# A change to a kernel

A Trainium2 kernel in Tile for eight cores. Each change is traced through the code before it is run; then its result is given, and at the end why.

## The inputs

From the reference program:

~~~python
D_MODEL = 1024
BATCH = 1
SEQ = 1024
DEPTH = 1
CHUNK = 64
D_MIX = D_MODEL
GDN_HEADS = 4
GDN_HEAD_DIM = 128
GDN_WIDTH = GDN_HEADS * GDN_HEAD_DIM
SC_WIDTH = D_MIX - GDN_WIDTH
SC_GROUPS = 8
GDN_CONV = 4
SC_CONV = 3
D_FF = -(-8 * D_MODEL // (3 * 256)) * 256
RMS_EPS = 1e-6
L2_EPS = 1e-6
Q_OFF = 0
K_OFF = GDN_WIDTH
V_OFF = 2 * GDN_WIDTH
Z_OFF = 3 * GDN_WIDTH
A_OFF = 4 * GDN_WIDTH
BETA_OFF = A_OFF + GDN_HEADS
SCB_OFF = BETA_OFF + GDN_HEADS
SCC_OFF = SCB_OFF + SC_WIDTH
SCH_OFF = SCC_OFF + SC_WIDTH
D_IN = SCH_OFF + SC_WIDTH
kernel_name = "hybrid_gdn_shortconv_adaln_block"
_drawn_inputs = setup_float32
def setup_float32(seed: int = 0) -> dict:
    key = jax.random.key(0)
    ks = jax.random.split(key, 20)
    f32 = jnp.float32
    nrm = lambda k, shape, scale: jax.random.normal(k, shape, f32) * scale
    dt = jnp.exp(jax.random.uniform(ks[8], (DEPTH, GDN_HEADS), f32, math.log(1e-3), math.log(1e-1)))
    return {
        "x": nrm(ks[0], (BATCH, SEQ, D_MODEL), 1.0),
        "c": nrm(ks[1], (BATCH, D_MODEL), 1.0),
        "w_ada": nrm(ks[2], (DEPTH, D_MODEL, 6 * D_MODEL), 0.5 * D_MODEL ** -0.5),
        "b_ada": nrm(ks[3], (DEPTH, 6 * D_MODEL), 0.02),
        "norm1_w": 1.0 + nrm(ks[4], (DEPTH, D_MODEL), 0.02),
        "w_in": nrm(ks[5], (DEPTH, D_MODEL, D_IN), D_MODEL ** -0.5),
        "conv_qkv_w": nrm(ks[6], (DEPTH, GDN_CONV, 3 * GDN_WIDTH), GDN_CONV ** -0.5),
        "A_log": jnp.log(jax.random.uniform(ks[7], (DEPTH, GDN_HEADS), f32, 1.0, 16.0)),
        "dt_bias": dt + jnp.log(-jnp.expm1(-dt)),
        "gdn_norm_w": 1.0 + nrm(ks[9], (DEPTH, GDN_HEAD_DIM), 0.02),
        "conv_short_w": nrm(ks[10], (DEPTH, SC_CONV, SC_WIDTH), SC_CONV ** -0.5),
        "w_out": nrm(ks[11], (DEPTH, D_MIX, D_MODEL), D_MIX ** -0.5),
        "norm2_w": 1.0 + nrm(ks[12], (DEPTH, D_MODEL), 0.02),
        "w_gate": nrm(ks[13], (DEPTH, D_MODEL, D_FF), D_MODEL ** -0.5),
        "w_up": nrm(ks[14], (DEPTH, D_MODEL, D_FF), D_MODEL ** -0.5),
        "w_down": nrm(ks[15], (DEPTH, D_FF, D_MODEL), D_FF ** -0.5),
        "norm_f_w": 1.0 + nrm(ks[16], (D_MODEL,), 0.02),
    }
def setup_float32(seed=0):
    import zlib
    import numpy as np
    out = dict(_drawn_inputs(seed))
    spreads = {}
    factors = {'norm1_w': 5.691, 'gdn_norm_w': 64.0, 'norm2_w': 53.549, 'norm_f_w': 8.744}
    for name, (base, spread) in spreads.items():
        noise = np.random.default_rng([zlib.crc32(name.encode()), seed]).standard_normal(out[name].shape)
        drawn = base * np.exp(spread * noise) if base else spread * noise
        out[name] = __import__('jax').numpy.asarray(drawn.astype(out[name].dtype))
    for name, factor in factors.items():
        out[name] = (out[name] * factor).astype(out[name].dtype)
    return out
def setup_inputs():
    return {k: jnp.asarray(v).astype(jnp.bfloat16) for k, v in setup_float32(0).items()}
~~~

## The kernel

This version passes the check below.

~~~python
import numpy as np
import ml_dtypes
import concourse.bass as bass
from concourse import mybir
ACT = mybir.ActivationFunctionType
ALU = mybir.AluOpType
AX = mybir.AxisListType
BF = mybir.dt.bfloat16
F32 = mybir.dt.float32
P = 128
LEVELS = (1, 2, 4, 8, 16, 32, 64)
def input_shard_spec():
    eight = ("core_a", "core_b", "hbm")
    return {"w_ada": (None, eight, None), "c": (None, eight)}
def _constants():
    i = np.arange(P)
    r, c = i[:, None], i[None, :]
    upper = (r <= c).astype(np.float32)
    mats = [
        (r == c).astype(np.float32),
        upper,
        -upper,
        np.where(c >= r, 0.0, -1e30),
        np.where(r > c, 0.0, -1e30),
    ]
    for s in LEVELS:
        same = (r // (2 * s)) == (c // (2 * s))
        mats.append((same & (r % (2 * s) >= s) & (c % (2 * s) < s)).astype(np.float32))
    return np.concatenate(mats, axis=1).astype(ml_dtypes.bfloat16)
def kernel(tc, ins, outs):
    nc = tc.nc
    V, S, G, T = nc.vector, nc.scalar, nc.gpsimd, nc.tensor
    groups = [list(range(8))]
    with tc.sbuf_pool(name="sb", bufs=1) as sb, tc.sbuf_pool(name="wst", bufs=1) as wst, \
            tc.psum_pool(name="ps", bufs=1) as pp:
        def ps(shape, dt=F32):
            return pp.tile(shape, dt, name="g", tag="g", bufs=4)
        def bank(tag, shape, dt=F32):
            return pp.tile(shape, dt, name=tag, tag=tag, bufs=1)
        bulk = []
        def load(out, in_, after=None, depth=3):
            d = nc.sync.dma_start(out=out, in_=in_)
            for prev in ([bulk[-depth]] if len(bulk) >= depth else []) + ([after] if after is not None else []):
                tc.add_manual_dep(
                    d.ins, prev.ins.name,
                    mybir.DependencyInfo(mybir.DependencyClass.Sync, mybir.DependencyReason.DATA),
                    reason="bounded DMA queue",
                )
            bulk.append(d)
            return d
        S.preload_act_table_set("natural_log_exp_and_others")
        const_np = _constants()
        ncm = const_np.shape[1]
        cdram = nc.inline_tensor(const_np, name="cmats")
        cm = sb.tile([P, ncm], BF, name="cm")
        wa = wst.tile([P, 2048], BF, name="wa")
        nc.sync.dma_start(out=wa[:], in_=ins["w_ada"][0, :, 0:2048])
        ccol = sb.tile([P, 1], BF, name="ccol")
        S.dma_start(out=ccol[:], in_=ins["c"][0, :].rearrange("(p o) -> p o", o=1))
        S.dma_start(out=cm[:, 0:P], in_=cdram[:, 0:P])
        pid = nc.sync.partition_id()
        xt = sb.tile([P, 1024], BF, name="xt")
        nc.sync.dma_start(out=xt[:], in_=ins["x"][0, bass.ds(pid * P, P), :])
        xh = sb.tile([4, 1024], BF, name="xh")
        nc.sync.dma_start(out=xh[:], in_=ins["x"][0, bass.ds(((pid + 7) & 7) * P + 124, 4), :])
        par = sb.tile([P, P], BF, name="par")
        V.memset(par[:], 0.0)
        row = lambda ap: ap.rearrange("(r f) -> r f", f=P)
        S.dma_start(out=par[0:48, :], in_=row(ins["b_ada"][0]))
        S.dma_start(out=par[48:56, :], in_=row(ins["norm1_w"][0]))
        S.dma_start(out=par[64:112, :], in_=row(ins["conv_qkv_w"][0].rearrange("j n -> (j n)")))
        G.dma_start(out=par[56:64, :], in_=row(ins["norm2_w"][0]))
        G.dma_start(out=par[112:124, :], in_=row(ins["conv_short_w"][0].rearrange("j n -> (j n)")))
        G.dma_start(out=par[124:125, :], in_=ins["gdn_norm_w"][0:1, :])
        dta = sb.tile([P, 8], BF, name="dta")
        G.dma_start(out=dta[:, 0:4], in_=ins["dt_bias"][0:1, :].to_broadcast([P, 4]))
        G.dma_start(out=dta[:, 4:8], in_=ins["A_log"][0:1, :].to_broadcast([P, 4]))
        mask_dram = nc.inline_tensor(
            np.array([[0.0]] + [[1.0]] * 7, dtype=np.float32), name="hmask")
        hm = sb.tile([P, 1], F32, name="hm")
        nc.sync.dma_start(out=hm[:], in_=mask_dram[bass.ds(pid, 1), :].to_broadcast([P, 1]))
        win = ins["w_in"][0].rearrange("(k p) n -> p k n", p=P)
        wab = sb.tile([P, 8, 8], BF, name="wab")
        nc.sync.dma_start(out=wab[:], in_=win[:, :, 2048:2056])
        def wtile():
            return wst.tile([P, 8, 512], BF, name="win", tag="win", bufs=10)
        def load_win(c0, after=None):
            t = wtile()
            load(t[:, 0:4, :], win[:, 0:4, c0:c0 + 512], after)
            load(t[:, 4:8, :], win[:, 4:8, c0:c0 + 512], after)
            return t
        ones = sb.tile([P, P], BF, name="ones")
        V.memset(ones[:], 1.0)
        nones = sb.tile([P, P], BF, name="nones")
        V.memset(nones[:], -1.0)
        o128 = sb.tile([P, P], BF, name="o128")
        V.memset(o128[:], 1.0 / 128)
        o1024 = sb.tile([P, P], BF, name="o1024")
        V.memset(o1024[:], 1.0 / 1024)
        ceps = sb.tile([P, P], BF, name="ceps")
        V.memset(ceps[:], 2.0 ** -13)
        eps6 = sb.tile([P, 1], F32, name="eps6")
        V.memset(eps6[:], 1e-6)
        epsq = sb.tile([P, 1], F32, name="epsq")
        V.memset(epsq[:], 128e-12)
        mhalf = sb.tile([P, 4], F32, name="mhalf")
        V.memset(mhalf[:], -0.5)
        Q = sb.tile([P, 6, 2, 2, P], BF, name="Q", tag="big6")
        V.memset(Q[:], 0.0)
        Sl = sb.tile([P, 8, 64], BF, name="Sl")
        V.memset(Sl[:, 0, :], 0.0)
        def bc_h(m, n=4):
            return m.unsqueeze(1).to_broadcast([P, n, P])
        dump = bank("q1", [P, 4, P])
        def warm(n):
            for _ in range(n):
                T.matmul(dump[:], ones[:], bc_h(nones[:]), start=True, stop=True, skip_group_check=True)
        warm(7)
        ident = cm[:, 0:P]
        Um = cm[:, P:2 * P]
        nU = cm[:, 2 * P:3 * P]
        maskT = cm[:, 3 * P:4 * P]
        maskS = cm[:, 4 * P:5 * P]
        lvl = {s: cm[:, (5 + i) * P:(6 + i) * P] for i, s in enumerate(LEVELS)}
        ce = sb.tile([P, 1], F32, name="ce")
        S.activation(ce[:], ccol[:], ACT.Exp, scale=-1.0)
        V.tensor_scalar(ce[:], ce[:], 1.0, None, ALU.add)
        V.reciprocal(ce[:], ce[:])
        cact = sb.tile([P, 1], BF, name="cact")
        V.tensor_tensor(cact[:], ccol[:], ce[:], ALU.mult)
        def ada_send(pa, n, nm):
            st = sb.tile([P, n], F32, name=nm + "s")
            cp = V.tensor_copy(st[:], pa[:])
            al = sb.tile([P, 8, n], F32, name=nm + "a")
            with tc.collective(replica_groups=groups, shared_outs=[al[:]], sems=1) as cc:
                (rv,) = cc.sems
                inc = cc.remote_dma_broadcast_einops(al[:], st[:], remote_sem=rv, repeat="R p f -> S p R f")
                cc.wait_inc(rv, inc, acquire=[al[:]])
            return al, cp
        pa1 = ps([P, 16])
        for j in range(16):
            T.matmul(pa1[:, j:j + 1], wa[:, j * P:(j + 1) * P], cact[:], start=True, stop=True)
        al1, cp1 = ada_send(pa1, 16, "m1")
        w_k = load_win(512)
        load(cm[:, P:ncm], cdram[:, P:ncm], after=cp1)
        w_v = load_win(1024)
        w_q = load_win(0)
        wa2 = wtile()[:].rearrange("p k n -> p (k n)")
        load(wa2, ins["w_ada"][0, :, 2048:6144])
        w_z = load_win(1536)
        w_sc = load_win(2056 + 512)
        w_sh = load_win(2056 + 1024)
        w_sb = load_win(2056)
        nf = sb.tile([P, 1024], BF, name="nf")
        load(nf[:], ins["norm_f_w"].rearrange("(o n) -> o n", o=1).to_broadcast([P, 1024]))
        wo = [wtile(), wtile()]
        woutv = ins["w_out"][0].rearrange("(k p) n -> p k n", p=P)
        for hf in range(2):
            for kh in (1, 0):
                load(wo[hf][:, 4 * kh:4 * kh + 4, :], woutv[:, 4 * kh:4 * kh + 4, hf * 512:(hf + 1) * 512])
        scr = sb.tile([P, 1024], BF, name="scr")
        ssx = sb.tile([P, 2], F32, name="ssx")
        S.activation(scr[0:4, :], xh[:], ACT.Square, accum_out=ssx[0:4, 1:2])
        S.activation(scr[:], xt[:], ACT.Square, accum_out=ssx[:, 0:1])
        rsx = sb.tile([P, 2], F32, name="rsx")
        for i, n in ((1, 4), (0, P)):
            S.activation(rsx[0:n, i:i + 1], ssx[0:n, i:i + 1], ACT.Ln, scale=1.0 / 1024, bias=eps6[0:n])
            S.activation(rsx[0:n, i:i + 1], rsx[0:n, i:i + 1], ACT.Exp, scale=-0.5)
        nea = sb.tile([P, 4], F32, name="nea")
        S.activation(nea[:], dta[:, 4:8], ACT.Exp)
        pp_ = ps([P, P], BF)
        T.transpose(pp_[:], par[:], ident)
        parT = sb.tile([P, P], F32, name="parT")
        V.tensor_copy(parT[:], pp_[:])
        tap = sb.tile([P, 48], F32, name="tap")
        V.tensor_scalar(tap[:], parT[:, 64:112], 0.5, None, ALU.mult)
        warm(4)
        dgq = sb.tile([P, 3, 16, P], BF, name="dgq", tag="big12")
        dgs = sb.tile([P, 12, P], BF, name="dgs")
        def diag(gi, j, i, eng=V):
            c = j * 12 + gi * 4 + i
            if eng is S:
                S.activation(dgq[:, gi, j * 4 + i, :], ident, ACT.Copy, scale=tap[:, c:c + 1])
            else:
                eng.tensor_scalar(dgq[:, gi, j * 4 + i, :], ident, tap[:, c:c + 1], None, ALU.mult)
        xn = sb.tile([P, 1024], BF, name="xn", tag="n2")
        V.tensor_scalar(xh[:], xh[:], rsx[0:4, 1:2], None, ALU.mult)
        V.tensor_scalar(xn[:], xt[:], rsx[:, 0:1], None, ALU.mult)
        pt = [ps([P, 4, 132], BF) for _ in range(2)]
        for k in range(8):
            T.transpose(pt[k // 4][:, k % 4, 0:4], xh[:, k * P:(k + 1) * P], cm[0:4, 0:4])
        for k in range(8):
            T.transpose(pt[k // 4][:, k % 4, 4:132], xn[:, k * P:(k + 1) * P], ident)
        warm(5)
        for j in range(4):
            for i in range(4):
                diag(1, j, i)
        for j in range(4):
            for i in range(4):
                diag(2, j, i, G)
        mod1 = sb.tile([P, 16], F32, name="mod1")
        V.tensor_reduce(out=mod1[:], in_=al1[:].rearrange("p r f -> p f r"), op=ALU.add, axis=AX.X)
        V.tensor_tensor(mod1[:], mod1[:], parT[:, 0:16], ALU.add)
        G1 = sb.tile([P, 8], F32, name="G1")
        V.scalar_tensor_tensor(G1[:], mod1[:, 8:16], 1.0, parT[:, 48:56], ALU.add, ALU.mult)
        hT = sb.tile([P, 8, 132], BF, name="hT")
        for k in (0, 4, 1, 5, 2, 6, 3, 7):
            if k < 4:
                V.tensor_scalar(hT[:, k, :], pt[0][:, k, :], G1[:, k:k + 1], mod1[:, k:k + 1], ALU.mult, ALU.add)
            else:
                S.activation(hT[:, k, :], pt[1][:, k - 4, :], ACT.Identity, scale=G1[:, k:k + 1], bias=mod1[:, k:k + 1])
        V.tensor_scalar(hT[:, :, 0:4], hT[:, :, 0:4], hm[:], None, ALU.mult)
        KO = (0, 4, 1, 5, 2, 6, 3, 7)
        def run(gen):
            for _ in gen:
                pass
        def g_mm(dst, w, i, halo):
            for n, k in enumerate(KO):
                T.matmul(dst, w[:, k, i * P:(i + 1) * P], hT[:, k, 0 if halo else 4:132], start=n == 0, stop=n == 7)
                if n == 3:
                    yield
        def g_proj_halo(w, o):
            for pr in range(2):
                t = ps([P, 2, 132])
                for i in range(2):
                    yield from g_mm(t[:, i, :], w, 2 * pr + i, True)
                    if i == 0:
                        yield
                if pr == 0:
                    S.activation(o[:, 0:2, :], t[:], ACT.Copy)
                else:
                    V.tensor_copy(o[:, 2:4, :], t[:])
                yield
        def g_proj_plain(w, t):
            for i in range(4):
                yield from g_mm(t[:, i, :], w, i, False)
                yield
        def conv_mm(t, psb, gi, i, ti):
            for j in range(4):
                T.matmul(t[:, ti, :], dgq[:, gi, j * 4 + i, :], psb[:, i, 1 + j:129 + j], start=j == 0, stop=j == 3)
        tht = [sb.tile([P, 4, P], F32, name=f"tht{i}") for i in range(2)]
        nth = [0]
        def silu2(o, t, n, scale):
            th = tht[nth[0] % 2]
            nth[0] += 1
            S.activation(th[:, 0:n, :], t, ACT.Tanh, scale=scale)
            V.scalar_tensor_tensor(o, th[:, 0:n, :], 1.0, t, ALU.add, ALU.mult)
        def g_conv_silu(psb, gi, o):
            t = ps([P, 4, P])
            for i in range(4):
                conv_mm(t, psb, gi, i, i)
                yield
            silu2(o[:], t[:], 4, 1.0)
            yield
        pab = bank("q0", [P, 8])
        for n, k in enumerate(KO):
            T.matmul(pab[:], hT[:, k, 4:132], wab[:, k, :], start=n == 0, stop=n == 7)
        ga = sb.tile([P, 4], F32, name="ga")
        V.tensor_tensor(ga[:], pab[:, 0:4], dta[:, 0:4], ALU.add)
        be = sb.tile([P, 4], F32, name="be")
        gm = sb.tile([P, 4], F32, name="gm")
        V.scalar_tensor_tensor(gm[:], ga[:], -1.0, ga[:], ALU.mult, ALU.max)
        S.activation(be[:], pab[:, 4:8], ACT.Exp, scale=-1.0)
        S.activation(gm[:], gm[:], ACT.Exp, scale=-1.0)
        S.activation(gm[:], gm[:], ACT.Ln, bias=1.0)
        S.preload_act_table_set("exp_and_others")
        V.scalar_tensor_tensor(gm[:], ga[:], 0.0, gm[:], ALU.max, ALU.add)
        gf = sb.tile([P, 4], F32, name="gf")
        V.scalar_tensor_tensor(gf[:], gm[:], -1.0, nea[:], ALU.mult, ALU.mult)
        ghl = sb.tile([P, 2, 4], BF, name="ghl")
        V.tensor_copy(ghl[:, 0, :], gf[:])
        V.tensor_tensor(ghl[:, 1, :], gf[:], ghl[:, 0, :], ALU.subtract)
        gU = sb.tile([P, 2, 4, P], BF, name="gU")
        for i in range(2):
            V.tensor_tensor(gU[:, i], bc_h(Um), ghl[:, i, :].unsqueeze(2).to_broadcast([P, 4, P]), ALU.mult)
        pk = sb.tile([P, 4, 132], BF, name="pk")
        run(g_proj_halo(w_k, pk))
        V.tensor_scalar(be[:], be[:], 1.0, None, ALU.add)
        beta = sb.tile([P, 4], F32, name="beta")
        V.reciprocal(beta[:], be[:])
        nbeta = sb.tile([P, 4], F32, name="nbeta")
        V.tensor_scalar(nbeta[:], beta[:], -1.0, None, ALU.mult)
        gb = [ghl[:, i, :].unsqueeze(2).to_broadcast([P, 4, P]) for i in range(2)]
        E = sb.tile([P, 4, P], BF, name="E")
        ET = sb.tile([P, 4, P], BF, name="ET")
        egcb = sb.tile([P, 4, P], BF, name="egcb")
        egct = sb.tile([P, 4], F32, name="egct")
        eglc = sb.tile([P, 4], F32, name="eglc")
        kT = sb.tile([P, 4, P], BF, name="kT")
        ksq = sb.tile([P, 4, P], BF, name="ksq")
        tk = []
        pD = bank("i0", [P, 4, P])
        T.matmul(pD[:], Um, gb[0], start=True, stop=False)
        T.matmul(pD[:], Um, gb[1], start=False, stop=False)
        T.matmul(pD[:], nones[:], gU[:, 0], start=False, stop=False)
        T.matmul(pD[:], nones[:], gU[:, 1], start=False, stop=False)
        T.matmul(pD[:], ident, bc_h(maskS), start=False, stop=True)
        for g in range(2):
            t = ps([P, 2, P])
            for i in range(2):
                conv_mm(t, pk, 1, 2 * g + i, i)
            tk.append(t)
        for g in range(2):
            hs = slice(2 * g, 2 * g + 2)
            silu2(kT[:, hs, :], tk[g][:], 2, 1.0)
            G.tensor_tensor(ksq[:, hs, :], kT[:, hs, :], kT[:, hs, :], ALU.mult)
        S.activation(E[:], pD[:], ACT.Exp)
        pDT = bank("q0", [P, 4, P])
        T.matmul(pDT[:], nU, gb[0], start=True, stop=False)
        T.matmul(pDT[:], nU, gb[1], start=False, stop=False)
        T.matmul(pDT[:], ones[:], gU[:, 0], start=False, stop=False)
        T.matmul(pDT[:], ones[:], gU[:, 1], start=False, stop=False)
        T.matmul(pDT[:], ident, bc_h(maskT), start=False, stop=True)
        pgc = bank("q1", [P, 4])
        T.matmul(pgc[:], Um, ghl[:, 0, :], start=True, stop=False)
        T.matmul(pgc[:], Um, ghl[:, 1, :], start=False, stop=True)
        nar = sb.tile([P, 4], F32, name="nar")
        s1 = sb.tile([P, 4], F32, name="s1")
        rec = sb.tile([P, 4], F32, name="rec")
        X = sb.tile([P, 4, P], BF, name="X")
        Xm = sb.tile([P, 7, 4, P], BF, name="Xm", tag="act7")
        pG, pss = [], []
        for g in range(2):
            t = ps([P, 2, P])
            for hh in range(2):
                h = 2 * g + hh
                T.matmul(t[:, hh, :], kT[:, h, :], kT[:, h, :], start=True, stop=True)
            pG.append(t)
        for g in range(2):
            t = bank(f"i{1 - g}", [P, 2])
            for hh in range(2):
                h = 2 * g + hh
                T.matmul(t[:, hh:hh + 1], ksq[:, h, :], ones[:, 0:1], start=True, stop=True)
            pss.append(t)
        S.activation(ET[:], pDT[:], ACT.Exp)
        S.activation(egct[:], pgc[:], ACT.Exp)
        TW = [sb.tile([P, 2, 2, P], BF, name=f"TW{g}") for g in range(2)]
        for g in range(2):
            hs = slice(2 * g, 2 * g + 2)
            V.tensor_scalar(s1[:, hs], pss[g][:], 1e-6, None, ALU.add)
            V.reciprocal(rec[:, hs], s1[:, hs])
            V.tensor_tensor(nar[:, hs], rec[:, hs], nbeta[:, hs], ALU.mult)
            for hh in range(2):
                h = 2 * g + hh
                V.scalar_tensor_tensor(X[:, h, :], pG[g][:, hh, :], nar[:, h:h + 1], E[:, h, :], ALU.mult, ALU.mult)
            V.tensor_tensor(Xm[:, 0, hs], X[:, hs], bc_h(lvl[1], 2), ALU.mult)
            V.tensor_tensor(Xm[:, 1, hs], X[:, hs], bc_h(lvl[2], 2), ALU.mult)
            V.tensor_tensor(TW[g][:, 0], Xm[:, 0, hs], bc_h(ident, 2), ALU.add)
        fillers = []
        def F(n):
            while n > 0 and fillers:
                try:
                    next(fillers[0])
                    n -= 1
                except StopIteration:
                    fillers.pop(0)
        vT = sb.tile([P, 4, P], BF, name="vT")
        qT = sb.tile([P, 4, P], BF, name="qT")
        pv = sb.tile([P, 4, 132], BF, name="pv")
        pq = sb.tile([P, 4, 132], BF, name="pq")
        ktok = sb.tile([P, 4, P], BF, name="ktok")
        nkw = sb.tile([P, 4, P], BF, name="nkw")
        kd = sb.tile([P, 4, P], BF, name="kd")
        vv = sb.tile([P, 4, P], BF, name="vv")
        narE = sb.tile([P, 4], F32, name="narE")
        br = sb.tile([P, 4], F32, name="br")
        eglI = sb.tile([P, 4, P], BF, name="eglI")
        qsq = sb.tile([P, 4, P], BF, name="qsq")
        qd = sb.tile([P, 4, P], BF, name="qd")
        attn = sb.tile([P, 4, P], BF, name="attn")
        zs = sb.tile([P, 4, P], BF, name="zs")
        yT = sb.tile([P, 8, P], BF, name="yT")
        pc = sb.tile([P, 4, 132], BF, name="pc")
        uc = sb.tile([P, 4, 132], BF, name="uc")
        sbb = sb.tile([P, 4, P], BF, name="sbb")
        xT = sb.tile([P, 8, P], BF, name="xT")
        box = {}
        def f_ktok():
            ptk = ps([P, 4, P], BF)
            for h in range(4):
                T.transpose(ptk[:, h, :], kT[:, h, :], ident)
            S.activation(ktok[:], ptk[:], ACT.Copy)
            yield
            pR = ps([P, 4, P])
            T.matmul(pR[:], ones[:], gU[:, 0], start=True, stop=False)
            T.matmul(pR[:], ones[:], gU[:, 1], start=False, stop=True)
            S.activation(egcb[:], pR[:], ACT.Exp)
            S.activation(eglc[:], pR[:, :, P - 1], ACT.Exp)
            yield
        def f_vv():
            ptv = ps([P, 4, P], BF)
            for h in range(4):
                T.transpose(ptv[:, h, :], vT[:, h, :], ident)
            yield
            V.tensor_tensor(vv[:], ptv[:], br[:].unsqueeze(2).to_broadcast([P, 4, P]), ALU.mult)
            yield
        def f_diagq():
            for j in range(4):
                for i in range(4):
                    diag(0, j, i, V)
                yield
        def f_attn():
            S.activation(qsq[:], qT[:], ACT.Square, scale=1.024)
            V.tensor_tensor(qd[:], qT[:], egcb[:], ALU.mult)
            pKQ = ps([P, 4, P])
            for h in range(4):
                T.matmul(pKQ[:, h, :], kT[:, h, :], qT[:, h, :], start=True, stop=True)
            V.tensor_tensor(attn[:], pKQ[:], ET[:], ALU.mult)
            yield
        def f_ada2():
            pa2 = ps([P, 32])
            for j in range(32):
                T.matmul(pa2[:, j:j + 1], wa2[:, j * P:(j + 1) * P], cact[:], start=True, stop=True)
                if j % 8 == 7:
                    yield
            box["al2"], _ = ada_send(pa2, 32, "m2")
            yield
        def f_z():
            t = ps([P, 4, P])
            yield from g_proj_plain(w_z, t)
            silu2(zs[:], t[:], 4, 0.5)
            V.tensor_scalar(zs[:], zs[:], parT[:, 124:125], 0.5, ALU.mult, ALU.mult)
            yield
        def f_sh():
            for pr in range(2):
                t = ps([P, 2, 132])
                for i in range(2):
                    yield from g_mm(t[:, i, :], w_sh, 2 * pr + i, True)
                    if i == 0:
                        yield
                V.tensor_tensor(uc[:, 2 * pr:2 * pr + 2, :], t[:], pc[:, 2 * pr:2 * pr + 2, :], ALU.mult)
                yield
        def f_sb():
            t = ps([P, 4, P])
            yield from g_proj_plain(w_sb, t)
            S.activation(sbb[:], t[:], ACT.Copy)
            yield
        def f_scconv():
            t = ps([P, 4, P])
            for i in range(4):
                for j in range(3):
                    T.matmul(t[:, i, :], dgs[:, j * 4 + i, :], uc[:, i, 2 + j:130 + j], start=j == 0, stop=j == 2)
                yield
            V.tensor_tensor(yT[:, 4:8, :], t[:], sbb[:], ALU.mult)
            yield
        def f_xT():
            px = ps([P, 8, P], BF)
            for k in range(8):
                T.transpose(px[:, k, :], xt[:, k * P:(k + 1) * P], ident)
                if k % 4 == 3:
                    yield
            S.activation(xT[:], px[:], ACT.Copy)
            yield
        fillers += [g_proj_halo(w_v, pv), g_conv_silu(pv, 2, vT), f_vv(), f_diagq(),
                    g_proj_halo(w_q, pq), g_conv_silu(pq, 0, qT), f_attn(), f_ada2()]
        for g in range(2):
            hs = slice(2 * g, 2 * g + 2)
            q0 = bank(f"q{g}", [P, 2, P])
            for hh in range(2):
                T.matmul(q0[:, hh, :], Xm[:, 0, 2 * g + hh, :], ident, start=True, stop=True)
            V.tensor_tensor(TW[g][:, 1], q0[:], bc_h(ident, 2), ALU.add)
        run(f_ktok())
        for i in range(2, 7):
            G.tensor_tensor(Xm[:, i], X[:], bc_h(lvl[LEVELS[i]]), ALU.mult)
        G.tensor_tensor(br[:], s1[:], mhalf[:], ALU.pow)
        G.tensor_tensor(br[:], br[:], beta[:], ALU.mult)
        G.tensor_tensor(narE[:], nar[:], egct[:], ALU.mult)
        G.tensor_tensor(nkw[:], ktok[:], narE[:].unsqueeze(2).to_broadcast([P, 4, P]), ALU.mult)
        G.tensor_tensor(kd[:], ktok[:], ET[:, :, P - 1:P].to_broadcast([P, 4, P]), ALU.mult)
        G.tensor_tensor(eglI[:], bc_h(ident), eglc[:].unsqueeze(2).to_broadcast([P, 4, P]), ALU.mult)
        qb = [bank(f"q{g}", [P, 128]) for g in range(2)]
        ib = [bank(f"i{g}", [P, 256]) for g in range(2)]
        F(2)
        for li in range(1, 7):
            s = LEVELS[li]
            nb = 64 // s
            half = lambda ap, b: ap.rearrange("p (b t i) -> p b t i", t=2, i=s)[:, :, b, :]
            for g in range(2):
                qp = qb[g][:].rearrange("p (h b i) -> p h b i", h=2, i=s)
                for hh in range(2):
                    T.matmul(qp[:, hh], Xm[:, li, 2 * g + hh, :], half(TW[g][:, 1, hh, :], 1), start=True, stop=True)
                qall = Q[:, li - 1, g].rearrange("p h c -> p (h c)")
                S.activation(half(qall, 1), qb[g][:].rearrange("p (b i) -> p b i", i=s), ACT.Copy)
            F(2)
            for g in range(2):
                tw = TW[g]
                qs = Q[:, li - 1, g]
                tp = ib[g][:].rearrange("p (t h b i) -> p t h b i", t=2, h=2, i=s)
                if li < 6:
                    for hh in range(2):
                        T.matmul(tp[:, 1, hh], tw[:, 0, hh, :], half(qs[:, hh, :], 1), start=True, stop=True)
                for hh in range(2):
                    T.matmul(tp[:, 0, hh], qs[:, hh, :], half(tw[:, 0, hh, :], 0), start=True, stop=True)
                for t in ((1, 0) if li < 6 else (0,)):
                    dst = half(tw[:, t].rearrange("p h c -> p (h c)"), t)
                    src = ib[g][:, 128 * t:128 + 128 * t].rearrange("p (b i) -> p b i", i=s)
                    V.tensor_tensor(dst, dst, src, ALU.add)
            F(2)
        Pk = sb.tile([P, 4, P], BF, name="Pk")
        for g in range(2):
            t = bank(f"q{g}", [P, 2, P])
            for hh in range(2):
                T.matmul(t[:, hh, :], TW[g][:, 0, hh, :], kd[:, 2 * g + hh, :], start=True, stop=True)
            if g == 0:
                V.tensor_copy(Pk[:, 0:2, :], t[:])
            else:
                S.activation(Pk[:, 2:4, :], t[:], ACT.Copy)
        ABs = sb.tile([P, 4, 2, 192], BF, name="ABs")
        pab_ = [[ps([P, 2, 192]) for e in range(2)] for g in range(2)]
        for g in range(2):
            for e in range(2):
                for hh in range(2):
                    T.matmul(pab_[g][e][:, hh, 0:P], ident, eglI[:, 2 * g + hh, :], start=hh == 0, stop=False, skip_group_check=True)
        for g in range(2):
            for e in range(2):
                for hh in range(2):
                    h = 2 * g + hh
                    T.matmul(pab_[g][e][:, hh, 0:P], nkw[:, h, :], Pk[:, h, :], start=False, stop=False, skip_group_check=True)
                    T.matmul(pab_[g][e][:, hh, P:192], Pk[:, h, :], vv[:, h, 64 * e:64 * e + 64], start=False, stop=hh == 1, skip_group_check=True)
            V.tensor_copy(ABs[:, 2 * g:2 * g + 2, 0, :], pab_[g][0][:])
            S.activation(ABs[:, 2 * g:2 * g + 2, 1, :], pab_[g][1][:], ACT.Copy)
        rx = sb.tile([P, 8, 192], BF, name="rx")
        def a2a(dst, src):
            with tc.collective(replica_groups=groups, shared_outs=[dst], sems=1) as cc:
                (rv,) = cc.sems
                inc = cc.remote_dma_broadcast_einops(dst, src, remote_sem=rv, rearrange="R P S F -> S P R F")
                cc.wait_inc(rv, inc, acquire=[dst])
        a2a(rx[:], ABs[:].rearrange("p h e f -> p (h e) f"))
        for j in range(12):
            G.tensor_scalar(dgs[:, j, :], ident, parT[:, 112 + j:113 + j], None, ALU.mult)
        fillers += [f_z(), g_proj_halo(w_sc, pc), f_sh(), f_sb(), f_scconv()]
        F(1000)
        PA = sb.tile([P, 4, P], BF, name="PA")
        tpa = ps([P, 4, P])
        for h in range(4):
            T.matmul(tpa[:, h, :], TW[h // 2][:, 0, h % 2, :], attn[:, h, :], start=True, stop=True)
        S.activation(PA[:], tpa[:], ACT.Copy)
        run(f_xT())
        oA = sb.tile([P, 4, P], BF, name="oA")
        pOA = ps([P, 4, P])
        for h in range(4):
            T.matmul(pOA[:, h, :], ident, qd[:, h, :], start=True, stop=False)
            T.matmul(pOA[:, h, :], nkw[:, h, :], PA[:, h, :], start=False, stop=True)
        V.tensor_copy(oA[:], pOA[:])
        pO = [bank(f"q{g}", [P, 2, P]) for g in range(2)]
        for g in range(2):
            for hh in range(2):
                T.matmul(pO[g][:, hh, :], vv[:, 2 * g + hh, :], PA[:, 2 * g + hh, :], start=hh == 0, stop=False, skip_group_check=True)
        pW = [bank("i1", [P, 4, P]), ps([P, 4, P])]
        def f_wo():
            for m in range(8):
                for k in range(4, 8):
                    T.matmul(pW[m // 4][:, m % 4, :], wo[m // 4][:, k, (m % 4) * P:(m % 4 + 1) * P], yT[:, k, :],
                             start=(m % 4 == 0 and k == 4), stop=False, skip_group_check=True)
                yield
        fillers.append(f_wo())
        S.preload_act_table_set("natural_log_exp_and_others")
        pS = bank("i0", [P, 64])
        V.tensor_copy(Sl[:, 1, :], rx[:, 0, P:192])
        for j in range(1, 7):
            T.matmul(pS[:], rx[:, j, 0:P], Sl[:, j, :], start=True, stop=True)
            V.tensor_tensor(Sl[:, j + 1, :], pS[:], rx[:, j, P:192], ALU.add)
            F(1)
        Sx = sb.tile([P, 8, 64], BF, name="Sx")
        a2a(Sx[:], Sl[:])
        F(1000)
        Sxh = Sx[:].rearrange("p (h e) c -> p h (e c)", e=2)
        al2 = box["al2"]
        mod2 = sb.tile([P, 32], F32, name="mod2")
        V.tensor_reduce(out=mod2[:], in_=al2[:].rearrange("p r f -> p f r"), op=ALU.add, axis=AX.X)
        V.tensor_tensor(mod2[:], mod2[:], parT[:, 16:48], ALU.add)
        G2 = sb.tile([P, 8], F32, name="G2")
        V.scalar_tensor_tensor(G2[:], mod2[:, 16:24], 1.0, parT[:, 56:64], ALU.add, ALU.mult)
        identf = sb.tile([P, P], F32, name="identf")
        V.tensor_copy(identf[:], ident)
        sqo = sb.tile([P, 4, P], BF, name="sqo")
        rso = sb.tile([P, 4, P], F32, name="rso")
        zr = sb.tile([P, 4, P], BF, name="zr")
        for g in range(2):
            hs = slice(2 * g, 2 * g + 2)
            for hh in range(2):
                T.matmul(pO[g][:, hh, :], Sxh[:, 2 * g + hh, :], oA[:, 2 * g + hh, :], start=False, stop=hh == 1, skip_group_check=True)
            S.activation(sqo[:, hs, :], pO[g][:], ACT.Square)
        for g in range(2):
            hs = slice(2 * g, 2 * g + 2)
            pn = ps([P, 2, P])
            T.matmul(pn[:], ceps[:], qsq[:, hs, :], start=True, stop=False)
            T.matmul(pn[:], o128[:], sqo[:, hs, :], start=False, stop=True)
            S.activation(rso[:, hs, :], pn[:], ACT.Ln, bias=epsq[:])
            S.activation(zr[:, hs, :], rso[:, hs, :], ACT.Exp, scale=-0.5)
            V.tensor_tensor(zr[:, hs, :], zr[:, hs, :], zs[:, hs, :], ALU.mult)
            V.tensor_tensor(yT[:, hs, :], pO[g][:], zr[:, hs, :], ALU.mult)
        x1T = sb.tile([P, 8, P], F32, name="x1T", tag="big6")
        sq2 = sb.tile([P, 8, P], BF, name="sq2")
        pn2 = ps([P, P])
        for hf in range(2):
            for k in range(4):
                for m in range(4 * hf, 4 * hf + 4):
                    T.matmul(pW[hf][:, m % 4, :], wo[hf][:, k, (m % 4) * P:(m % 4 + 1) * P], yT[:, k, :],
                             start=False, stop=(m % 4 == 3 and k == 3), skip_group_check=True)
        for m in range(8):
            V.scalar_tensor_tensor(x1T[:, m, :], pW[m // 4][:, m % 4, :], mod2[:, m:m + 1], xT[:, m, :], ALU.mult, ALU.add)
            S.activation(sq2[:, m, :], x1T[:, m, :], ACT.Square)
            T.matmul(pn2[:], o1024[:], sq2[:, m, :], start=m == 0, stop=m == 7)
        rs2 = sb.tile([P, P], F32, name="rs2")
        S.activation(rs2[:], pn2[:], ACT.Ln, bias=eps6[:])
        S.activation(rs2[:], rs2[:], ACT.Exp, scale=-0.5)
        xh2 = sb.tile([P, 8, P], BF, name="xh2", tag="n2")
        h2T = sb.tile([P, 8, P], BF, name="h2T")
        for q in range(2):
            V.tensor_tensor(xh2[:, 4 * q:4 * q + 4, :], x1T[:, 4 * q:4 * q + 4, :], bc_h(rs2[:]), ALU.mult)
        for m in range(8):
            if m < 4:
                S.activation(h2T[:, m, :], xh2[:, m, :], ACT.Identity, scale=G2[:, m:m + 1], bias=mod2[:, 8 + m:9 + m])
            else:
                V.tensor_scalar(h2T[:, m, :], xh2[:, m, :], G2[:, m:m + 1], mod2[:, 8 + m:9 + m], ALU.mult, ALU.add)
        S.preload_act_table_set("silu_and_others")
        wgv = ins["w_gate"][0].rearrange("(k p) n -> p k n", p=P)
        wuv = ins["w_up"][0].rearrange("(k p) n -> p k n", p=P)
        wdv = ins["w_down"][0].rearrange("(f p) n -> p f n", p=P)
        fgs = [(f, min(4, 22 - f)) for f in range(0, 22, 4)]
        wds, wgu = [], []
        for f0, n in fgs:
            c = slice(f0 * P, (f0 + n) * P)
            gu = []
            for wv in (wgv, wuv):
                wt = wtile()
                load(wt[:, 0:4, 0:n * P], wv[:, 0:4, c])
                load(wt[:, 4:8, 0:n * P], wv[:, 4:8, c])
                gu.append(wt)
            wgu.append(gu)
            wd = wtile()
            wdt = wd[:].rearrange("p k n -> p (k n)").rearrange("p (f n) -> p f n", n=1024)
            load(wdt[:, 0:n, :], wdv[:, f0:f0 + n, :])
            wds.append(wdt)
        act = sb.tile([P, 22, P], BF, name="act", tag="act7")
        sg = [sb.tile([P, 4, P], BF, name=f"sg{i}") for i in range(2)]
        pdn = [bank("i0", [P, 512]), bank("q0", [P, 512])]
        f3 = sb.tile([P, 3, 1024], F32, name="f3", tag="big12")
        x1t, g2b, x2 = f3[:, 0, :], f3[:, 1, :], f3[:, 2, :]
        def down(gi):
            f0, n = fgs[gi]
            for nn in range(2):
                for i in range(n):
                    f = f0 + i
                    T.matmul(pdn[nn][:], act[:, f, :], wds[gi][:, i, nn * 512:(nn + 1) * 512],
                             start=f == 0, stop=f == 21, skip_group_check=True)
        def token_major(q, which):
            t = bank("q1", [P, 512])
            for i in range(4):
                m = 4 * q + i
                src = x1T[:, m, :] if which == 0 else mod2[:, 24 + m:25 + m].to_broadcast([P, P])
                T.transpose(t[:, i * P:(i + 1) * P], src, identf[:])
            V.tensor_copy((x1t, g2b)[which][:, q * 512:(q + 1) * 512], t[:])
        for gi, (f0, n) in enumerate(fgs):
            pg = ps([P, 4, P])
            for i in range(n):
                for k in range(8):
                    T.matmul(pg[:, i, :], wgu[gi][0][:, k, i * P:(i + 1) * P], h2T[:, k, :], start=k == 0, stop=k == 7)
            pu = ps([P, 4, P])
            for i in range(n):
                for k in range(8):
                    T.matmul(pu[:, i, :], wgu[gi][1][:, k, i * P:(i + 1) * P], h2T[:, k, :], start=k == 0, stop=k == 7)
            s_ = sg[gi % 2]
            S.activation(s_[:, 0:n, :], pg[:, 0:n, :], ACT.Silu)
            V.tensor_tensor(act[:, f0:f0 + n, :], pu[:, 0:n, :], s_[:, 0:n, :], ALU.mult)
            if 1 <= gi <= 4:
                token_major((gi - 1) % 2, (gi - 1) // 2)
            if gi > 0:
                down(gi - 1)
        S.preload_act_table_set("natural_log_exp_and_others")
        down(len(fgs) - 1)
        ssf = sb.tile([P, 2], F32, name="ssf")
        rsf = sb.tile([P, 1], F32, name="rsf")
        for q in range(2):
            sl = slice(q * 512, (q + 1) * 512)
            V.tensor_tensor(x2[:, sl], pdn[q][:], g2b[:, sl], ALU.mult)
            V.tensor_tensor(x2[:, sl], x2[:, sl], x1t[:, sl], ALU.add)
            S.activation(scr[:, sl], x2[:, sl], ACT.Square, accum_out=ssf[:, q:q + 1])
        V.tensor_tensor(rsf[:], ssf[:, 0:1], ssf[:, 1:2], ALU.add)
        S.activation(rsf[:], rsf[:], ACT.Ln, scale=1.0 / 1024, bias=eps6[:])
        S.activation(rsf[:], rsf[:], ACT.Exp, scale=-0.5)
        of = sb.tile([P, 1024], BF, name="of")
        V.scalar_tensor_tensor(of[:], x2, rsf[:], nf[:], ALU.mult, ALU.mult)
        oall = sb.tile([P, 8, 1024], BF, name="oall")
        with tc.collective(replica_groups=groups, shared_outs=[oall[:]], sems=1) as cc:
            (rv,) = cc.sems
            inc = cc.remote_dma_broadcast_einops(oall[:], of[:], remote_sem=rv, repeat="R p f -> S p R f")
            cc.wait_inc(rv, inc, acquire=[oall[:]])
        nc.sync.dma_start(out=outs[0].rearrange("b (r p) f -> p (b r) f", p=P), in_=oall[:])
~~~

## The check

Each version is built for the chip and then run in the instruction-level simulator with its race detector on. The run must end, and the outputs must be finite and agree with the reference within bounds. A version can fail by a data race, a semaphore race, a deadlock, NaN or inf, wrong values, a read of memory that it has not written, or a refusal by the build. The simulator fills memory that was never written with NaN and refuses most reads of bytes that still belong to an earlier tile. Tile gives a tile its slot at its first write; tiles of one tag take their slots in the order in which the code first writes them, while other ready work may be reordered; a deadlock over slots is found when the kernel is built.

## Change 1, to the kernel above

~~~diff
--- before.py
+++ after.py
@@ -28,6 +28,10 @@
         mats.append((same & (r % (2 * s) >= s) & (c % (2 * s) < s)).astype(np.float32))
     return np.concatenate(mats, axis=1).astype(ml_dtypes.bfloat16)
 def kernel(tc, ins, outs):
+    E_ = mybir.EngineType
+    with tc.manual_schedule(engines={E_.PE, E_.Activation, E_.DVE, E_.Pool}):
+        _body(tc, ins, outs)
+def _body(tc, ins, outs):
     nc = tc.nc
     V, S, G, T = nc.vector, nc.scalar, nc.gpsimd, nc.tensor
     groups = [list(range(8))]
@@ -192,7 +196,7 @@
         for k in range(8):
             T.transpose(pt[k // 4][:, k % 4, 4:132], xn[:, k * P:(k + 1) * P], ident)
         warm(5)
-        for j in range(4):
+        for j in range(2):
             for i in range(4):
                 diag(1, j, i)
         for j in range(4):
@@ -262,6 +266,8 @@
         V.scalar_tensor_tensor(gm[:], ga[:], -1.0, ga[:], ALU.mult, ALU.max)
         S.activation(be[:], pab[:, 4:8], ACT.Exp, scale=-1.0)
         S.activation(gm[:], gm[:], ACT.Exp, scale=-1.0)
+        for i in range(4):
+            diag(1, 2, i)
         S.activation(gm[:], gm[:], ACT.Ln, bias=1.0)
         S.preload_act_table_set("exp_and_others")
         V.scalar_tensor_tensor(gm[:], ga[:], 0.0, gm[:], ALU.max, ALU.add)
@@ -273,6 +279,8 @@
         gU = sb.tile([P, 2, 4, P], BF, name="gU")
         for i in range(2):
             V.tensor_tensor(gU[:, i], bc_h(Um), ghl[:, i, :].unsqueeze(2).to_broadcast([P, 4, P]), ALU.mult)
+        for i in range(4):
+            diag(1, 3, i)
         pk = sb.tile([P, 4, 132], BF, name="pk")
         run(g_proj_halo(w_k, pk))
         V.tensor_scalar(be[:], be[:], 1.0, None, ALU.add)
@@ -303,7 +311,7 @@
         for g in range(2):
             hs = slice(2 * g, 2 * g + 2)
             silu2(kT[:, hs, :], tk[g][:], 2, 1.0)
-            G.tensor_tensor(ksq[:, hs, :], kT[:, hs, :], kT[:, hs, :], ALU.mult)
+            V.tensor_tensor(ksq[:, hs, :], kT[:, hs, :], kT[:, hs, :], ALU.mult)
         S.activation(E[:], pD[:], ACT.Exp)
         pDT = bank("q0", [P, 4, P])
         T.matmul(pDT[:], nU, gb[0], start=True, stop=False)
@@ -436,6 +444,8 @@
             S.activation(sbb[:], t[:], ACT.Copy)
             yield
         def f_scconv():
+            for j in range(12):
+                V.tensor_scalar(dgs[:, j, :], ident, parT[:, 112 + j:113 + j], None, ALU.mult)
             t = ps([P, 4, P])
             for i in range(4):
                 for j in range(3):
@@ -506,7 +516,7 @@
             else:
                 S.activation(Pk[:, 2:4, :], t[:], ACT.Copy)
         ABs = sb.tile([P, 4, 2, 192], BF, name="ABs")
-        pab_ = [[ps([P, 2, 192]) for e in range(2)] for g in range(2)]
+        pab_ = [[ps([P, 2, 192]) for e in range(2)], [bank(f"i{e}", [P, 2, 192]) for e in range(2)]]
         for g in range(2):
             for e in range(2):
                 for hh in range(2):
@@ -526,8 +536,6 @@
                 inc = cc.remote_dma_broadcast_einops(dst, src, remote_sem=rv, rearrange="R P S F -> S P R F")
                 cc.wait_inc(rv, inc, acquire=[dst])
         a2a(rx[:], ABs[:].rearrange("p h e f -> p (h e) f"))
-        for j in range(12):
-            G.tensor_scalar(dgs[:, j, :], ident, parT[:, 112 + j:113 + j], None, ALU.mult)
         fillers += [f_z(), g_proj_halo(w_sc, pc), f_sh(), f_sb(), f_scconv()]
         F(1000)
         PA = sb.tile([P, 4, P], BF, name="PA")
@@ -536,6 +544,8 @@
             T.matmul(tpa[:, h, :], TW[h // 2][:, 0, h % 2, :], attn[:, h, :], start=True, stop=True)
         S.activation(PA[:], tpa[:], ACT.Copy)
         run(f_xT())
+        identf = sb.tile([P, P], F32, name="identf")
+        V.tensor_copy(identf[:], ident)
         oA = sb.tile([P, 4, P], BF, name="oA")
         pOA = ps([P, 4, P])
         for h in range(4):
@@ -571,8 +581,6 @@
         V.tensor_tensor(mod2[:], mod2[:], parT[:, 16:48], ALU.add)
         G2 = sb.tile([P, 8], F32, name="G2")
         V.scalar_tensor_tensor(G2[:], mod2[:, 16:24], 1.0, parT[:, 56:64], ALU.add, ALU.mult)
-        identf = sb.tile([P, P], F32, name="identf")
-        V.tensor_copy(identf[:], ident)
         sqo = sb.tile([P, 4, P], BF, name="sqo")
         rso = sb.tile([P, 4, P], F32, name="rso")
         zr = sb.tile([P, 4, P], BF, name="zr")
~~~

### Trace

1. The hunks, in order.
- `kernel` now wraps `_body` in `tc.manual_schedule(engines={PE, Activation, DVE, Pool})`: the order of those four engines' instructions becomes the order of the code.
- `diag(1, j, i)` runs for j 0..1 early; j=2 moves after the `gm` Exp, j=3 after `gU`. Buffer `dgq` (tag big12).
- `ksq` moves from Pool to Vector.
- The `dgs` diagonals move from Pool, before the fillers, to Vector inside `f_scconv`.
- `pab_[1]` moves from tag `g` (4 slots) to banks `i0`, `i1`.
- `identf` moves from after `G2` to after `run(f_xT())`.

2. Manual order and deadlock over slots. With four engines in code order, a tile of tag `g` gets its slot at first write and waits if none of the four is free. Question: does any engine meet, in code order, an instruction that waits for a later one on the same engine? A cycle needs a tile still to be read after the fourth later `g` tile's first write. The `g` tiles must be listed.

3. First `g` tiles: pa1 (1), pp_ (2), pt0 (3), pt1 (4). pa1's readers are `cp1`, traced before pp_. Then `g_proj_halo(w_k)` makes k0 (5), k1 (6). k0 needs pa1's slot, free. k1 takes pp_'s, read by `parT`. tk0 (7), tk1 (8) take pt0 and pt1, read by the `hT` writes before. pG0 (9), pG1 (10) take k0, k1, read into `pk`. All readers come earlier in code. The `tk` tiles are read by `silu2` before pG is written.

4. pG is read in the X loop before the fillers. `run(f_ktok())` makes ptk (11) and pR (12), taking tk0 and tk1. The fillers then create tiles in sequence: v0, v1, conv v, ptv, q0, q1, conv q, pKQ, pa2. Each is consumed within its generator before the next is made, since fillers run one at a time from `fillers[0]`. Code order holds.

5. Does F drain the ada and attention fillers before `pab_`? Yields: g_proj_halo per pr is 1 + 1 + 1 + 1 = 4, so 8; conv_silu 5; vv 2; diagq 4; proj q 8; conv 5; attn 1; ada2 5. Total 38. F calls: F(2), then six rounds of 2+2 = 24, so 26. The remaining 12 run in F(1000). At 26: 8+5+2+4 = 19, then 7 of the q projection. The seventh yield lies at the middle of the last `g_mm`, so q1 is partly written and its remaining four matmuls and its reader `V.tensor_copy(o[:, 2:4, :], t[:])` come after `F(1000)`.

6. That open tile matters. Between the loop and F(1000), the code writes `pab_` tiles. Before the change these were four `g` tiles while q1 was open: the fourth would need q1's slot, and q1's reader comes later in code. In the passing kernel the scheduler could reorder. Now only two `g` tiles are made there, plus i0 and i1. The slots: q1 holds one, q0 was read by `S.activation(o[:, 0:2, :], ...)`, the two tiles before it are conv v and ptv, both read. So pab_[0][0] and pab_[0][1] take slots of conv v and ptv, or whichever are free; no wait on q1. Next `g` tiles within F(1000): conv q takes q0's slot at worst, pKQ q1's slot, both after their readers. Closes.

7. PSUM count: tag g 4 banks, q0, q1, i0, i1 one each, 8 banks of 2 KiB. `[P, 2, 192]` F32 is 1536 bytes, within a bank; `[P, 4, P]` is 2048. Nothing grows. `px` is 8×128 bf16 = 2048.

8. Banks i0, i1 history: `pD` i0, `pss` i1 then i0, `ib` i0, i1, now `pab_[1]` i0, i1, then `pW[0]` i1, `pS` i0, `pdn[0]` i0. `ib` is last read at li=6: `V.tensor_tensor(dst, dst, src, ALU.add)`, before `pab_` is first written. `pW[0]` is first written in `f_wo`, after both ABs copies. `pS` likewise. For `pss`, g=0 takes i1 and g=1 takes i0 after `pD`'s `S.activation(E[:], pD[:], ACT.Exp)`, which stands earlier. No cycle.

9. Accumulation groups in `pab_[1]`: `start=hh == 0` clears the bank's bits, and hh=1's first write at 0:P overwrites a clear bit. The P:192 columns first arrive with start=False and find bits clear. The Trainium skill says first_mm clears the whole 2 KiB bank on the quadrants written, M=128 here, so every quadrant. Same in i0 and i1 as in `g`.

10. Does PE order hit a cross-engine cycle in code order? For its data, an instruction waits only for earlier traced ones, except through slots and generators, whose trace order is also code order. Remaining `g` tiles: pKQ, pa2, z, c0, c1, sh0, sh1, sb, scconv, tpa, px, pOA, then `pW[1]`, then pn, pn, pn2. `pW[1]` is allocated before pn but first written in f_wo; f_wo's m=4..7 write it. It stays until the x1T loop. pn0, pn1, pn2 take the other three slots, making four. Later pg, pu follow `x1T`. `pn2` read by rs2, earlier than pg. Closes.

11. f_wo drain: six F(1) then F(1000) finishes m=6,7 after `a2a(Sx)`. `pO` uses q0, q1; their previous tenants `t` for Pk were read by ABs' predecessors. `q1` is next `token_major`, after pO is read; `dump` early. `pab` at q0 is followed by `pDT` at q0: readers of pab are `ga` and the `be` Exp, both before.

12. Is `dgq` written before read? `dgq[:, 1, 8..11]` by `diag(1, 2, i)` and 12..15 by `diag(1, 3, i)`; first read in `conv_mm(t, pk, 1, ...)`, after `run(g_proj_halo(w_k, pk))`. Written first. gi=2 by Pool early, gi=0 by `f_diagq` before `g_proj_halo(w_q)`. `diag` needs `tap`, written earlier.

13. `dgs` on Vector: `parT` F32 scalar pointer, `ident` bf16, output bf16 in SBUF, legal. Written at the head of `f_scconv`, its only reader following. `ksq` on Vector has two SBUF inputs both at partition 0, so the different-quadrant hang clause does not apply. `identf` is read only in `token_major`; it is created before, within the same function.

14. Scheduling manual and collectives: remote DMA and `cc.wait_inc` instructions may be issued on engines; which engine is not printed. If Pool issues them in code order, does Pool block on a wait with needed work behind it? `a2a(rx)` used to be followed by the Pool `dgs`; now removed. `ada_send` m1 waits with `diag(2, ...)` behind it; it waits on peers' sends, and those depend on earlier work only. All cores run the same order, so the collectives match. m2 happens inside `f_ada2`, drained by F(1000) before `a2a(rx)`, though its consumer is late. No cycle.

15. DMA-side dependencies: `load(cm[:, P:ncm], ..., after=cp1)` depends on an earlier copy. `wtile` has 10 slots. Loads stay on SP, outside the manual set. In order: k, v, q, wa2, z, sc, sh, sb, wo0, wo1 = 10. FFN tiles are first written from code after h2T; each reuses a slot whose readers came earlier for the first ten: wg, wu, wd ×3 = 9, and gi=3's wg = 10 takes wo1, whose readers stand before. From the eleventh, gi=3's wu, the slot is that of gi=0's wg, whose readers come later in code, but those are PE instructions while the load is on SP. Does PE wait on a load waiting on PE? gi=0's matmuls need only tiles 1 and 2, loaded earlier on SP. `down(0)` frees wd0 after gi=1's gate and up matmuls, tiles 4 and 5. Each PE instruction needs only loads whose slot releases precede it. No cycle.

16. The slot question under manual order also touches SBUF tags: big6 (Q then x1T), big12 (dgq then f3), act7 (Xm then act), n2 (xn then xh2). Q's last reads are in the levels loop, dgq's in conv, Xm's at li=6, xn's in the transposes. All precede the new tenants in code.

17. Activation table sets: `preload_act_table_set("exp_and_others")` still follows the Ln with bias 1.0, and that order is now fixed. The level copies and Tanh follow. Ln after the second `natural_log_exp_and_others` preload; between it and the preload only f_wo and Sl work occurs. Squares and Copy are filler functions. In the fixed order the `f_z` Tanh stands before that preload. Values unchanged.

18. Weighing: every operand keeps its value, each moved write precedes its reader, and the fixed order has no slot wait pointing forward. The riskiest access is `pab_` written while q1 of `w_q` stays open; taking `bank(f"i{e}", ...)` for g=1 leaves two `g` slots enough. The builder's handling of collectives inside `manual_schedule` is not printed and remains the residual risk. The forecast is a pass.

Verdict before the run: it passes the check (chance of passing: 80 in 100).

### Result

The version passed the check.

## Why change 1 passed

A near version deadlocked:

~~~text
concourse.bass_interp.DeadlockException: Deadlock detected!
Tile win_1225 (needed by I-1226, InstDMACopy from kernel.py::46) is waiting for a slot of tag 'win' (without tag= or offset=, a tile's tag is its name) of pool 'wst' (bufs=10); all of that tag's slots are held by win_1219, win_1222, win_199, win_202, win_204, win_207, win_210, win_213, win_218, win_219.
Tile g_752 (needed by I-759, InstMatmult from kernel.py::523) is waiting for a slot of tag 'g' (without tag= or offset=, a tile's tag is its name) of pool 'ps' (bufs=4); all of that tag's slots are held by g_720, g_749, g_750, g_751.
[cut]
~~~

From that version to this one:

~~~diff
--- before.py
+++ after.py
@@ -517,5 +517,5 @@
                 S.activation(Pk[:, 2:4, :], t[:], ACT.Copy)
         ABs = sb.tile([P, 4, 2, 192], BF, name="ABs")
-        pab_ = [[ps([P, 2, 192]) for e in range(2)] for g in range(2)]
+        pab_ = [[ps([P, 2, 192]) for e in range(2)], [bank(f"i{e}", [P, 2, 192]) for e in range(2)]]
         for g in range(2):
             for e in range(2):
~~~

The easiest place to break is the tag `g`, which has `bufs=4`. F is called for 26 yields before `pab_`. `w_v` projection, its conv, `f_vv` and `f_diagq` use 8+5+2+4=19, so the `w_q` projection stops at its seventh of 8 yields. Its second tile has received 12 of its 16 matmuls. Its last four matmuls and its reader `V.tensor_copy(o[:, 2:4, :], t[:])` are issued only inside the later `F(1000)`.

The near version then wrote four `pab_` tiles under `g`, with PE, Activation, DVE and Pool held to code order. The message shows it: g_752, needed by a matmul, finds the slots held by g_720, g_749, g_750 and g_751. Line 523 of the near version is the `eglI` matmul into `pab_`, so the four consecutive names g_749 to g_752 are the `pab_` tiles, and g_720 is the one earlier tile still open, the second of the `w_q` projection. PE stops at the fourth, ahead of the matmuls that would free g_720. The `win` wait is likely a consequence: two new tiles took the `w_k` and `w_v` slots, and the third waits for `w_q`.

`bank(f"i{e}", [P, 2, 192])` leaves only two tiles on `g`. Banks `i0` and `i1` were last read by the level loop's `V.tensor_tensor(dst, dst, src, ALU.add)`, earlier in code. In the passing kernel before the change, the scheduler could move the remaining projection work ahead. The rule of a slot at first write is stated in the check, and the fixed order comes from `tc.manual_schedule`; the message shows the two meeting.

On a chip. No chip run of this version is shown, and a pass in the simulator leaves that open.

The trace in hindsight. The forecast was right. Steps 5, 6 and 8 decided it: the 26 and 38 yields recount, and the fourth `g` tile needing the open slot is what the near run shows.

Step 14 is false: "drained by F(1000) before `a2a(rx)`". The `a2a(rx[:], ...)` call precedes `F(1000)`, and `f_ada2` starts only there.

Step 5: the four matmuls "come after `F(1000)`"; they run inside it.

Step 17: "only f_wo and Sl work occurs"; the `sqo` Squares and the `mod2` work also precede that Ln.

The doubt of step 14 about Pool blocking was a guess; by default `cc.wait_inc` executes nothing and holds no engine, and later accesses to the acquired buffer wait for the count. So the wait of `ada_send` m1 for the peers' sends, in step 14, does not hold `diag(2, ...)`: those Pool diagonals do not touch `al1`. The pass settles the doubt of step 18 about the build.

To carry over. When engines are fixed to code order, count the generator yields up to each new PSUM allocation and list any half-written tile. The other slots of its tag must suffice at least until its remaining matmuls are issued.
